# A change to a kernel

A Trainium2 kernel in Tile. Each change is traced through the code before it is run; then its result is given, and at the end why.

## The inputs

From the reference program:

~~~python
D_MODEL = 1024
BATCH = 1
SEQ = 1024
DEPTH = 1
HEAD_DIM = 64
A_Q_HEADS = 8
A_KV_HEADS = 2
A_WIDTH = A_Q_HEADS * HEAD_DIM
A_KV_WIDTH = A_KV_HEADS * HEAD_DIM
WINDOW = 128
BLOCK = 128
B_WIDTH = 256
B_BLOCKS = 4
B_BLOCK_DIM = B_WIDTH // B_BLOCKS
CONV_WIDTH = 4
LRU_C = 8.0
C_HEADS = 4
C_WIDTH = C_HEADS * HEAD_DIM
DECAY_RANK = 32
AICL_RANK = 32
VRES_RANK = 16
C_SHIFT_WIDTH = 3 * C_WIDTH + DECAY_RANK + AICL_RANK
GN_EPS = 64e-5
D_MIX = A_WIDTH + B_WIDTH + C_WIDTH
SPLIT_SIZES = (A_WIDTH, A_KV_WIDTH, A_KV_WIDTH, A_WIDTH,
               B_WIDTH, B_WIDTH,
               C_SHIFT_WIDTH, C_WIDTH)
D_IN = sum(SPLIT_SIZES)
LN_EPS = 1e-5
ALPHA = (2 * DEPTH) ** 0.25
BETA = (8 * DEPTH) ** -0.25
_first_inputs = first_inputs
_narrow_inputs = first_inputs
DEPTH_2 = 2
N_A = DEPTH_2 // 2
N_B = DEPTH_2 - N_A
N_META = 16
POOL_WINDOWS = (2, 4, 8, 16)
N_POOL_GROUPS = len(POOL_WINDOWS)
POOL_GROUP_DIM = D_MODEL // N_POOL_GROUPS
N_HEADS = 8
QK_NOPE_DIM = 128
def setup_inputs(seed=0):
    out = dict(first_inputs(seed))
    for name, value in second_inputs(seed + 1).items():
        if name != "x":
            out[name + "_2"] = value
    return out
def setup_inputs(seed=0):
    import zlib
    import numpy as np
    out = dict(_drawn_inputs(seed))
    spreads = {}
    factors = {'attn_sinks': 3.326,
     'meta_tokens_2': 3.48,
     'a_norm_2': 3.158,
     'a_scale_2': 3.119,
     'b_norm_2': 8.0,
     'b_q_norm_2': 8.0,
     'kv_norm_2': 8.0,
     'kv_lat_norm_2': 8.0,
     'router_g_bias_2': 22.047,
     'router_e_bias_2': 6.861}
    for name, (base, spread) in spreads.items():
        noise = np.random.default_rng([zlib.crc32(name.encode()), seed]).standard_normal(out[name].shape)
        drawn = base * np.exp(spread * noise) if base else spread * noise
        out[name] = __import__('jax').numpy.asarray(drawn.astype(out[name].dtype))
    for name, factor in factors.items():
        out[name] = (out[name] * factor).astype(out[name].dtype)
    return out
~~~

## The kernel

This version passes the check below. Parts that the changes do not touch are left out, as marked.

~~~python
import itertools
import numpy as np
from contextlib import ExitStack
import concourse.bacc as bacc
import concourse.bass as bass
import concourse.tile as tile
from concourse import mybir
from concourse._compat import with_exitstack
from concourse.bass_utils import run_bass_kernel_spmd
F32 = mybir.dt.float32
F32R = mybir.dt.float32r
BF16 = mybir.dt.bfloat16
I32 = mybir.dt.int32
AF = mybir.ActivationFunctionType
ALU = mybir.AluOpType
AX = mybir.AxisListType
PSUM = bass.MemoryType.PSUM
DRAM = bass.MemoryType.DRAM
D = 1024
S = 1024
NMETA = 16
L = S + NMETA
NT = 9
NE = 32
FE = 256
BIG = 1048576.0
EPS = 1e-6
def rows_of(i):
    return NMETA if i == 0 else 128
def tok0(i):
    return 0 if i == 0 else NMETA + 128 * (i - 1)
# ... lines 32 to 38 stand in the diff
    c = {}
    c["ident"] = np.eye(128, dtype=f)
    c["upper"] = (p[:, None] < p[None, :]).astype(f)
    tok = np.zeros((128, 2, NT), f)
    for i in range(NT):
        tok[:, 0, i] = tok0(i) + p + 1
        tok[:, 1, i] = tok0(i) + p + 1 - NMETA
    c["tok1"] = tok.reshape(128, 2 * NT)
    valid = np.ones((128, 2, NT), f)
    valid[NMETA:, 0, 0] = 0
    valid[:, 1, 0] = 0
    c["valid"] = valid.reshape(128, 2 * NT)
    c["iota"] = np.broadcast_to(p.astype(f), (128, 128)).copy()
    return {"ident": c["ident"], "base": np.concatenate([c[n] for n, _ in BASE_CONST], 1)}
def packed(a):
    cols = lambda x: x.reshape(-1, 128).T
    v = {}
# ... lines 56 to 62 stand in the diff
    v["sink"] = np.broadcast_to(a["attn_sinks"][0], (128, 8))
    o = {"vec": np.ascontiguousarray(np.concatenate([v[n] for n, _ in VECTORS], 1))}
    gw = np.zeros((128, 2, 2, 128), np.float32)
    for g, n in enumerate(("lru_wa", "lru_wx")):
        for b in range(4):
            r = slice((b % 2) * 64, (b % 2) * 64 + 64)
            gw[r, g, b // 2, r] = a[n][0, b]
    o["gw"] = gw
    w2 = np.stack([a["rwkv_w2"][0], a["rwkv_a2"][0]], 1)
    o["w2"] = np.ascontiguousarray(np.concatenate([w2] * 3, 0))
    return o
def moe_rows(lay):
    return (L, 0) if lay == 0 else (S, NMETA)
class Ctx:
    pass
def setup(K, ctx, cst):
    nc, tc = K.nc, K.tc
    K.const = ctx.enter_context(tc.tile_pool(name="const", bufs=1))
    K.small = K.moec = K.work = K.wring = None
    K.dram = ctx.enter_context(tc.tile_pool(name="dram", bufs=1, space=DRAM))
    K.ident = K.const.tile([128, 128], F32, name="ident")
    nc.scalar.dma_start(K.ident, cst["ident"])
    vec = K.const.tile([128, sum(n for _, n in VECTORS)], F32, name="vec")
    nc.scalar.dma_start(vec, K.A["vec"])
    K.vec = {}
    o = 0
    for name, n in VECTORS:
        K.vec[name] = vec[:, o:o + n]
        o += n
    K.vec["conv_w"] = K.vec["conv_w"].rearrange("p (q w) -> p q w", q=2)
# ... lines 93 to 98 left out
    K.upper_b = K.const.tile([128, 128], BF16, name="upper_b")
    nc.vector.tensor_copy(K.upper_b, K.upper)
    K.ones_b = K.const.tile([128, 128], BF16, name="ones_b")
    nc.vector.memset(K.ones_b, 1.0)
    K.mhalf = K.const.tile([128, 1], F32, name="mhalf")
    nc.vector.memset(K.mhalf, -0.5)
    K.rank8 = K.const.tile([128, 8], F32, name="rank8")
    nc.vector.tensor_scalar(K.rank8, K.iota[:, 0:8], -1.0, 8.0, op0=ALU.mult, op1=ALU.add)
    K.rank4 = K.rank8[:, 4:8]
    K.hn_d = [K.dram.tile([moe_rows(l)[0], D], F32, name=f"hn_d{l}") for l in range(2)]
    K.y_d = [K.dram.tile([2 * moe_rows(l)[0], D], F32, name=f"y_d{l}") for l in range(2)]
CH = 32
NCH = S // CH
HC = 0.5 * float(np.exp(-0.5))
# ... lines 113 to 115 left out
def first_constants():
# ... lines 117 to 120 left out
    sm = np.ones((128, 256), f)
    sm[:, ::CH] = 0
    c["scanm"] = sm
# ... lines 124 to 142 left out
def split(nc, src, hi, lo, scale=None):
    if scale is None:
        nc.scalar.activation(hi, src, AF.Copy)
    else:
        nc.scalar.activation(hi, src, AF.Copy, scale=scale)
    if scale is None:
        nc.vector.tensor_tensor(lo, src, hi.bitcast(F32), op=ALU.subtract)
    else:
        nc.vector.scalar_tensor_tensor(lo, src, scale, hi.bitcast(F32), op0=ALU.mult, op1=ALU.subtract)
class First:
    def __init__(f, K, cst):
        f.K = K
        nc, tc, A = K.nc, K.tc, K.A
        f.nc, f.tc, f.A = nc, tc, A
# ... lines 157 to 165 left out
        v = f.v = K.vec
# ... lines 167 to 172 left out
        nc.scalar.activation(sp[:, 0, :], sp[:, 0, :], AF.Exp, scale=-1.0)
# ... lines 174 to 185 left out
    def load_x(f):
        nc, K = f.nc, f.K
        f.xT = (f.arena[:, 0:8192].rearrange("p (j t) -> p j t", j=8).bitcast(F32R),
                f.arena[:, 8192:16384].rearrange("p (j t) -> p j t", j=8).bitcast(F32R))
        for i in range(8):
            x = f.io.tile([128, D], F32, name="x_in", tag="x_in", bufs=2)
            nc.sync.dma_start(x, f.A["x"][0, i * 128:(i + 1) * 128, :])
            for a in range(2):
                tp = f.ps.tile([128, 4, 128], F32, name="tpx", tag=("tpp", "yt")[a])
# ... lines 195 to 198 left out
    def mtile(f, cols, sink, eng=None):
        nc, K = f.nc, f.K
        m = sum(n for _, n in cols)
        raw = f.wp.tile([128, 8, 128], F32, name="wraw", tag="wraw", bufs=1)
# ... lines 203 to 218 left out
        nc, K, v = f.nc, f.K, f.v
# ... lines 220 to 226 left out
            nc.vector.scalar_tensor_tensor(xs[:m], d[:m], v["mu"][:m, mucol:mucol + 1], cs[:m, 1:S + 1], op0=ALU.mult,
                                           op1=ALU.add)
# ... lines 229 to 243 left out
    def low_rank(f, B, x3):
        nc, v = f.nc, f.v
        w3 = B.tile([96, 2, 256], F32R, name="w3", bufs=1)
        raw = B.tile([96, 2, 256], F32, name="w2", bufs=1)
# ... lines 248 to 263 left out
    def prep(f, P, u):
        nc, K, v = f.nc, f.K, f.v
        ts = slice(u * 256, (u + 1) * 256)
        W = [128, 2, 256]
        T = lambda n, b=1: P.tile(W, F32, name="p_" + n, tag="p_" + n, bufs=b)
# ... lines 269 to 278 left out
        tt, stt, gt = nc.vector.tensor_tensor, nc.vector.scalar_tensor_tensor, nc.gpsimd.tensor_tensor
# ... lines 280 to 287 left out
        tt(kk, kk, sq, op=ALU.mult)
        t = P.tile(W, F32, name="p_t", tag="p_w", bufs=3)
        stt(t, a, -1.0, bc("rwkv_ka"), op0=ALU.add, op1=ALU.mult)
        stt(k, t, 1.0, k, op0=ALU.add, op1=ALU.mult)
        tt(a, kk, a, op=ALU.mult)
        gt(t, r, bc("rwkv_rk"), op=ALU.mult)
        gt(t, t, k, op=ALU.mult)
# ... lines 295 to 297 left out
        stt(fl(bon), ps, 0.5, fl(vv), op0=ALU.mult, op1=ALU.mult)
# ... lines 299 to 303 left out
        gt(sg, Ls, sg, op=ALU.subtract)
        nc.scalar.activation(e, sg, AF.Exp, scale=-HC)
# ... lines 306 to 308 left out
        nc.scalar.activation(e2, Ls, AF.Exp, scale=-HC)
        nc.gpsimd.tensor_copy(f.pc[:, :, u * 8:(u + 1) * 8], e2[:, :, CH - 1::CH])
        gt(r, r, e2, op=ALU.mult)
        nc.scalar.dma_start(dr(f.d_op, 3, 4)[:, 0], r)
        e3 = P.tile(W, F32, name="p_e3", tag="p_w", bufs=3)
        nc.scalar.activation(e3, Ls, AF.Exp, scale=HC)
        tt(a, a, e3, op=ALU.mult)
        nc.scalar.dma_start(dr(f.d_op, 0, 1)[:, 0], a)
        gt(k, k, e3, op=ALU.mult)
# ... lines 318 to 355 left out
    def chain_load(f, R, g):
# ... lines 357 to 359 left out
        sh = lambda i: f.d_op[i, :, ts].rearrange("(q p) t -> p q t", p=128)
# ... lines 361 to 383 left out
    def chain(f, R, g, c, L):
        nc, K, v = f.nc, f.K, f.v
        bk, ar, vb, zb = f.bk[g % 2]
        ars, bon, yall = L
        if True:
            st = f.ps.tile([128, 512], F32, name="rs", tag="rs")
# ... lines 390 to 401 left out
            X = R.tile([128, 2, 64], F32, name="X", tag="X", bufs=2)
# ... lines 403 to 438 left out
    def chain_out(f, R, g, L):
        nc, K, v = f.nc, f.K, f.v
        ars, bon, yall = L
        ts = slice(g * 128, (g + 1) * 128)
        W = [128, 4, 64]
# ... lines 444 to 446 left out
        nc.vector.tensor_tensor(yall, yall, mean.to_broadcast(W), op=ALU.subtract)
# ... lines 448 to 453 left out
        nc.vector.tensor_tensor(yall, yall, var.to_broadcast(W), op=ALU.mult)
# ... lines 455 to 466 left out
    def gate(f, cols, m, eng=None):
        nc = f.nc
        def sink(h, ps):
# ... lines 470 to 473 left out
    def lru(f, P):
        nc, K, v = f.nc, f.K, f.v
        stt = nc.vector.scalar_tensor_tensor
        gw = P.tile([128, 2, 2, 128], F32, name="gw", bufs=1)
        nc.scalar.dma_start(gw, f.A["gw"])
        for q in range(2):
# ... lines 480 to 484 left out
            for h in range(2):
                t0 = h * 512
                T = lambda n, b=1: P.tile([128, 512], F32, name="u_" + n, tag="u_" + n, bufs=b)
# ... lines 488 to 513 left out
    def swa_kv(f, P):
        nc, K = f.nc, f.K
# ... lines 516 to 518 left out
        def vsink(h, ps):
            t = f.wp.tile([128, 512], F32, name="vch", tag="st", bufs=1)
            nc.scalar.activation(t, ps, AF.Copy)
            tp = f.ps.tile([128, 4, 128], F32, name="tpv", tag="tpp")
# ... lines 523 to 531 left out
    def swa_block(f, P, m, n, qT):
        nc, K, v = f.nc, f.K, f.v
# ... lines 534 to 537 left out
        sm = P.tile([128, 5, 2], F32, name="sm", tag="sm", bufs=3)
        for g in range(2):
# ... lines 540 to 544 left out
            nc.vector.tensor_tensor_reduce(s[:, g, k0:], sc[:, g, k0:], f.cst["maskw"][:, k0:], 1.0, v["sink"][:, hd:hd + 1],
                                           ALU.add, ALU.max, sm[:, 0, g:g + 1])
        sk = v["sink"][:, m::4]
        nc.vector.tensor_tensor(sm[:, 1, :], sk, sm[:, 0, :], op=ALU.subtract)
        nc.vector.tensor_scalar(sm[:, 0, :], sm[:, 0, :], -1.0, None, op0=ALU.mult)
        nc.scalar.activation(sm[:, 1, :], sm[:, 1, :], AF.Exp)
        for g in range(2):
            nc.scalar.activation(s[:, g, k0:], s[:, g, k0:], AF.Exp, bias=sm[:, 0, g:g + 1], accum_out=sm[:, 2, g:g + 1])
        nc.vector.tensor_tensor(sm[:, 2, :], sm[:, 2, :], sm[:, 1, :], op=ALU.add)
        nc.vector.reciprocal(sm[:, 3, :], sm[:, 2, :])
        tp = f.ps.tile([128, 2, 2, 128], F32, name="tpp", tag="tpp")
        b0 = k0 // 128
        for g in range(2):
            for b in range(b0, 2):
                nc.tensor.transpose(tp[:, g, b, :], s[:, g, b * 128:(b + 1) * 128], K.ident)
        pT = P.tile([128, 2, 2, 128], F32, name="pT", tag="pT", bufs=2)
        nc.scalar.activation(pT[:, :, b0:], tp[:, :, b0:], AF.Copy)
# ... lines 562 to 568 left out
        nc.vector.tensor_tensor(ob, o, sm[:, 3, :, None].to_broadcast([128, 2, 64]), op=ALU.mult)
        nc.tensor.transpose(f.oo[:, 1, n % 2], ob.rearrange("p g d -> p (g d)"), K.ident)
# ... lines 571 to 573 left out
    def out_weights(f):
# ... lines 575 to 577 left out
        for j in range(8):
            raw = f.wp.tile([128, D], F32, name="woraw", tag="wraw", bufs=1)
            if j < 4:
                nc.sync.dma_start(raw[0:64], wo[j * 64:j * 64 + 64, :])
                nc.sync.dma_start(raw[64:128], wo[256 + j * 64:256 + j * 64 + 64, :])
            else:
                nc.sync.dma_start(raw, wo[j * 128:(j + 1) * 128, :])
            split(nc, raw, f.whi[:, j, :], f.wlo[:, j, :])
    def out_proj(f, P, h):
        nc, K, A = f.nc, f.K, f.A
        whi, wlo = f.whi, f.wlo
        g = P.tile([128, 2, D], F32, name="lng", bufs=1)
        nc.scalar.dma_start(g[:, 0, :], A["ln_g"][0][None, :].to_broadcast([128, D]))
        nc.scalar.dma_start(g[:, 1, :], A["ln_b"][0][None, :].to_broadcast([128, D]))
        for i in range(8):
# ... lines 593 to 597 left out
            for c in range(2):
                cs = slice(c * 512, c * 512 + 512)
                ps = f.ps.tile([128, 512], F32, name="po", tag="acc", bufs=2)
# ... lines 601 to 610 left out
            nc.vector.tensor_scalar(x, x, mv[:, 0:1], mv[:, 3:4], op0=ALU.subtract, op1=ALU.mult)
            nc.gpsimd.tensor_tensor(x, x, g[:, 0, :], op=ALU.mult)
            nc.gpsimd.tensor_tensor(x, x, g[:, 1, :], op=ALU.add)
    def run(f, ctx):
        nc, tc, K = f.nc, f.tc, f.K
        with ExitStack() as st:
# ... lines 617 to 622 left out
            f.pc = yp.tile([128, 2, NCH], F32, name="pc", bufs=1)
            gates = [([(C_GB + q * 128, 128)], 4 + q) for q in range(2)] + [([(C_GC + q * 128, 128)], 6 + q) for q in range(2)]
            gates += [([(C_GA + m * 64, 64), (C_GA + 256 + m * 64, 64)], m) for m in range(4)]
            with pool("bk", "right") as R0:
                f.chain_init(R0)
                with pool("Dp") as Dp:
                    with pool("B") as B:
                        f.io = B
                        f.load_x()
                        f.c_cols(B)
# ... lines 633 to 637 left out
                    for cols, m in gates[:2]:
                        f.gate(cols, m, nc.gpsimd)
                    f.lru(Dp)
                for cols, m in gates[2:4]:
                    f.gate(cols, m, nc.gpsimd)
                with pool("Ep", "right") as P, pool("Fp") as R:
                    prev = None
                    for g in range(8):
                        L = f.chain_load(R, g)
                        for c in range(4):
                            f.chain(R, g, c, L)
                            if prev and c == 1:
                                f.chain_out(R, g - 1, prev)
                        prev = L
                    f.chain_out(R, 7, prev)
                    f.swa_kv(P)
                    for m in range(4):
                        f.gate(*gates[4 + m])
# ... lines 656 to 660 left out
            h = [hp.tile([128, D], F32, name=f"h{i}") for i in range(NT)]
            with pool("Op") as P:
                f.out_proj(P, h)
        return h
def first_max(K, v, n, rank, out, tag):
    nc = K.nc
    m = K.small.tile([128, NT, 1], F32, name="fm", tag=tag + "m", bufs=1)
    nc.vector.tensor_reduce(m, v, AX.X, ALU.max)
    eq = K.small.tile([128, NT, n], F32, name="fe", tag=tag + "e", bufs=1)
    nc.vector.tensor_tensor(eq, v, m.to_broadcast([128, NT, n]), op=ALU.is_equal)
    nc.vector.tensor_tensor(eq, eq, rank[:, None, :].to_broadcast([128, NT, n]), op=ALU.mult)
    k = K.small.tile([128, NT, 1], F32, name="fk", tag=tag + "k", bufs=1)
    nc.vector.tensor_reduce(k, eq, AX.X, ALU.max)
    nc.vector.tensor_tensor(out, eq, k.to_broadcast([128, NT, n]), op=ALU.is_equal)
    return m
# ... lines 676 to 683 stand in the diff
    g = P.tile([128, D], F32, name="fg", bufs=1)
    nc.scalar.dma_start(g, A["ffn_norm_2"][lay][None, :].to_broadcast([128, D]))
    lg = K.moec.tile([128, NT, 36], F32, name="lg", bufs=1)
    nc.vector.memset(lg[:, 0, :], 0.0)
    return wr, rb, g, lg
def moe_front(K, lay, P, i, x, C):
    nc = K.nc
# ... lines 691 to 781 stand in the diff
    nc.vector.tensor_scalar(z, ps[:, 0:64], 0.0, BIG, op0=ALU.is_equal, op1=ALU.mult)
    tab = P.tile([128, 2, 32], I32, name="tab", bufs=1)
    nc.vector.scalar_tensor_tensor(tab.rearrange("p a e -> p (a e)"), ps[:, 0:64], -1.0, z, op0=ALU.add, op1=ALU.add)
    return tab
def load_expert(K, lay, e):
    nc, A = K.nc, K.A
    gu = K.wring.tile([128, 2, 8, FE], F32, name="wgu", tag="gu", bufs=2)
    wd = K.wring.tile([128, 2, D], F32, name="wd", tag="wd", bufs=3)
    if isinstance(e, int):
        ws = [A[n][lay, e] for n in ("w_gate_2", "w_up_2", "w_down_2")]
        pats = ("(p j) f -> p j f", "(j p) d -> p j d")
    else:
        ws = [A[n][lay][bass.ds(e, 1)] for n in ("w_gate_2", "w_up_2", "w_down_2")]
        pats = ("o (p j) f -> p (o j) f", "o (j p) d -> p (o j) d")
    for q in range(2):
        nc.sync.dma_start(gu[:, q], ws[q].rearrange(pats[0], j=8))
    nc.sync.dma_start(wd, ws[2].rearrange(pats[1], j=2))
    return gu, wd
def halves(K, src):
    r = []
    for n in ("whi", "wlo"):
        t = K.work.tile([128, 1024], F32R, name=n, tag=n, bufs=4)
        r.append(t.rearrange("p (a b c) -> p a b c", a=src.shape[1], b=src.shape[2]))
    split(K.nc, src, r[0], r[1])
    return r
def expert(K, lay, w, src, dst, xg, y_d):
    nc = K.nc
    gu, wd = w
    nc.gpsimd.indirect_dma_start(out=xg, out_offset=None, in_=K.hn_d[lay],
                                 in_offset=bass.IndirectOffsetOnAxis(ap=src, axis=0),
                                 bounds_check=moe_rows(lay)[0] - 1, oob_is_err=False)
    xT = [K.work.tile([128, 8, 128], F32R, name=n, tag=n, bufs=2) for n in ("xThi", "xTlo")]
    for a in range(2):
        tp = K.ps_t.tile([128, 4, 128], F32, name="tp", tag="tp")
        for j in range(4):
            nc.tensor.transpose(tp[:, j, :], xg[:, (4 * a + j) * 128:(4 * a + j + 1) * 128], K.ident)
        split(nc, tp, xT[0][:, 4 * a:4 * a + 4, :], xT[1][:, 4 * a:4 * a + 4, :])
    pg = K.ps_m.tile([128, 2, FE], F32, name="pg", tag="pg")
    for b in range(4):
        hi, lo = halves(K, gu[:, :, 2 * b:2 * b + 2, :])
        for i in range(2):
            j = 2 * b + i
            mm3(nc, pg, (xT[0][:, j, :], xT[1][:, j, :]), (hi[:, :, i, :], lo[:, :, i, :]), start=j == 0, stop=j == 7)
    sg = K.work.tile([128, FE], F32, name="sg", tag="sg", bufs=2)
    nc.scalar.activation(sg, pg[:, 0, :], AF.Silu)
    hh = K.work.tile([128, FE], F32, name="hh", tag="hh", bufs=2)
    nc.vector.tensor_tensor(hh, sg, pg[:, 1, :], op=ALU.mult)
    th = K.ps_a.tile([128, 4, 128], F32, name="th", tag="acc")
    for j in range(2):
        nc.tensor.transpose(th[:, j, :], hh[:, j * 128:(j + 1) * 128], K.ident)
    hT = [K.work.tile([128, 2, 128], F32R, name=n, tag=n, bufs=2) for n in ("hhhi", "hhlo")]
    split(nc, th[:, 0:2, :], hT[0], hT[1])
    y = K.work.tile([128, D], F32, name="ye", tag="ye", bufs=2)
    py = K.ps_m.tile([128, 2, 512], F32, name="py", tag="py", bufs=1)
    for j in range(2):
        hi, lo = halves(K, wd[:, j:j + 1, :].rearrange("p o (q d) -> p o q d", q=2))
        for q in range(2):
            mm3(nc, py[:, q], (hT[0][:, j, :], hT[1][:, j, :]), (hi[:, 0, q, :], lo[:, 0, q, :]), start=j == 0, stop=j == 1)
    nc.scalar.activation(y, py.rearrange("p q d -> p (q d)"), AF.Copy)
    st = nc.gpsimd.indirect_dma_start(out=y_d, out_offset=bass.IndirectOffsetOnAxis(ap=dst, axis=0),
                                      in_=y, in_offset=None, bounds_check=2 * moe_rows(lay)[0] - 1, oob_is_err=False)
# ... lines 843 to 867 stand in the diff
    y_d = K.y_d[lay]
    n = moe_rows(lay)
    yv = y_d.rearrange("(j t) d -> t j d", j=2)
    for i in range(lay, NT):
        r = rows_of(i)
        y = P.tile([128, 2, D], F32, name="yc", tag="yc", bufs=K.ybufs)
        t0 = tok0(i) - n[1]
        nc.sync.dma_start(y[:r], yv[t0:t0 + r])
        for j in range(2):
            nc.vector.scalar_tensor_tensor(h[i][:r], y[:r, j], gate[:r, i, j:j + 1], h[i][:r], op0=ALU.mult, op1=ALU.add)
        yield i
def moe_more(K, lay, R, y_d):
    nc, tc = K.nc, K.tc
    n = nc.values_load(R["cnt"][0:1, 0:1], min_val=0, max_val=L)
    with tc.If(n > 128):
        nblk = (n + 127) // 128
        with K.pool("mov") as K.small:
            pos = K.small.tile([128, 2, NT], F32, name="pos2", bufs=1)
            nc.vector.tensor_copy(pos, R["pos"])
            with tc.For_i(1, nblk, 1) as b:
                nc.vector.tensor_scalar(pos, pos, -128.0, None, op0=ALU.add)
                tab = slot_table(K, R, pos, K.small)
                with tc.For_i(0, NE, 1) as e:
                    K.scat = []
                    w = load_expert(K, lay, e)
                    sd = K.small.tile([128, 2], I32, name="sd", bufs=1)
                    nc.vector.tensor_copy(sd[:, 0:1], tab[:, 0, bass.ds(e, 1)])
                    nc.vector.tensor_copy(sd[:, 1:2], tab[:, 1, bass.ds(e, 1)])
                    expert(K, lay, w, sd[:, 0:1], sd[:, 1:2], K.xg[0], y_d)
WIN = (2, 4, 8, 16)
ASCALE = float((128 + 64) ** -0.5)
def second_constants():
# ... lines 900 to 919 left out
    pos = np.arange(L).astype(f)
    inv = (np.float64(10000.0) ** (-(np.arange(0, 64, 2) / 64.0))).astype(f)
    ang = pos[:, None] * inv[None, :]
# ... lines 923 to 932 left out
    rq[0:64] = cs[NMETA:, q].T
    rq[64:96], rq[96:128] = -sn[NMETA:].T, sn[NMETA:].T
# ... lines 935 to 944 left out
    return ss[:rows, 2:3]
def bcast_row(K, P, src, name, n=D):
    t = P.tile([128, n], F32, name=name, bufs=1)
    K.nc.scalar.dma_start(t, src[None, :].to_broadcast([128, n]))
    return t
def load_const(K, P, cst, names):
    o = {}
    for n in names:
        t = P.tile(list(cst[n].shape), F32, name="c" + n, bufs=1)
        K.nc.scalar.dma_start(t, cst[n])
        o[n] = t
    return o
def pool_mixer(K, P, cst, h, then):
    nc, A = K.nc, K.A
    C = load_const(K, P, cst, ("band", "halo", "band0"))
# ... lines 960 to 966 stand in the diff
    nc.vector.tensor_tensor(raw, raw, s4, op=ALU.mult)
    w = [P.tile([128, 4, 2, 256], F32R, name=n, bufs=1) for n in ("awhi", "awlo")]
    split(nc, raw, w[0], w[1])
    hn = []
    for i in range(NT):
        r = rows_of(i)
        rs = rstd(K, P, h[i][:r], r, D, "a")
        t = P.tile([128, D], F32, name="hna", tag="hna", bufs=3)
        nc.vector.scalar_tensor_tensor(t[:r], h[i][:r], rs, g[:r], op0=ALU.mult, op1=ALU.mult)
        hn.append(t)
        pp = [P.tile([128, 8, 128], F32R, name=n, tag=n, bufs=2) for n in ("pphi", "pplo")]
        for a in range(2):
            ps = K.ps_t.tile([128, 4, 128], F32, name="pb", tag="tp")
            for b in range(4):
# ... lines 981 to 983 left out
                band = C["band0"][:, q, 0:16] if i == 0 else C["band"][:, q, :]
                nc.tensor.matmul(ps[:, b, :r], lhsT=t[:r, cs], rhs=band, start=True, stop=i == 0)
                if i == 1:
                    nc.tensor.matmul(ps[:, b, :16], lhsT=hn[0][:16, cs], rhs=C["band0"][:, q, 16:32], start=False, stop=True)
                elif i > 1:
                    nc.tensor.matmul(ps[:, b, :16], lhsT=hn[i - 1][:, cs], rhs=C["halo"][:, q, :], start=False, stop=True)
            split(nc, ps[:, :, :r], pp[0][:, 4 * a:4 * a + 4, :r], pp[1][:, 4 * a:4 * a + 4, :r])
        for a in range(2):
            ps = K.ps_a.tile([128, 512], F32, name="pa", tag="acc")
            for b in range(2):
                q = 2 * a + b
                for j in range(2):
                    mm3(nc, ps[:r, b * 256:(b + 1) * 256], (pp[0][:, 2 * q + j, :r], pp[1][:, 2 * q + j, :r]),
# ... lines 997 to 1000 left out
class Mla:
    def __init__(m, K, cst):
        m.K, m.cst = K, cst
        m.nc, m.A = K.nc, K.A
        m.oT_d = K.dram.tile([8, 128, S], F32, name="oT_d")
        m.h_d = K.dram.tile([S, D], F32, name="h_d")
        v = m.v = K.vec
# ... lines 1008 to 1013 left out
    def gained(m, P, src, k, n, gain, name, bufs=1):
        nc = m.nc
        raw = P.tile([128, k, n], F32, name=name + "r", tag=name + "r", bufs=bufs)
        nc.sync.dma_start(raw, src)
        w = [P.tile([128, k, n], F32R, name=name + x, tag=name + x, bufs=bufs) for x in ("hi", "lo")]
        for j in range(k):
            split(nc, raw[:, j], w[0][:, j], w[1][:, j], scale=gain[:, j:j + 1])
        return w
    def rope_op(m, P, ps, r, i, nh, out, tag):
        nc = m.nc
        c = m.rope[:r, i, 0][:, None, :].to_broadcast([r, nh, 64])
# ... lines 1025 to 1027 left out
        for a in range(2):
            s = m.rope[:r, i, 1, 32 * a:32 * a + 32][:, None, :].to_broadcast([r, nh, 32])
            nc.vector.tensor_tensor(w[:r, :, 32 * a:32 * a + 32], ps[:, :, 32 - 32 * a:64 - 32 * a], s, op=ALU.mult)
        sh = [r, nh, 2, 64]
        nc.vector.tensor_tensor(out, u[:r][:, :, None, :].to_broadcast(sh), w[:r][:, :, None, :].to_broadcast(sh), op=ALU.add)
    def front_weights(m, P):
        nc, K, A, v = m.nc, m.K, m.A, m.v
        m.wf = []
        for src, c, gain in ((A["w_dkv_2"], 320, v["kv_norm_2"]), (A["b_w_dq_2"][0], 384, v["b_norm_2"])):
            hi, lo = (P.tile([128, 8, c], F32R, name=f"wf{n}{c}", bufs=1) for n in ("hi", "lo"))
            for j in range(8):
                raw = P.tile([128, 384], F32, name="wfr", tag="wfr", bufs=4)
                nc.gpsimd.dma_start(raw[:, :c], src[j * 128:(j + 1) * 128, :])
                split(nc, raw[:, :c], hi[:, j], lo[:, j], scale=gain[:, j:j + 1])
            m.wf.append((hi, lo))
    def front(m, P, h, tiles):
        nc, K, A, v = m.nc, m.K, m.A, m.v
        m.rope = load_const(K, P, m.cst, ("rope",))["rope"]
        wkv, wq = m.wf
        for i in tiles:
# ... lines 1048 to 1050 left out
            rs = rstd(K, P, x[:r], r, D, "f")
# ... lines 1052 to 1054 left out
            nc.vector.tensor_scalar(hs[:r], x[:r], rs, None, op0=ALU.mult)
            hT = [P.tile([128, 8, 128], F32R, name=n, tag=n, bufs=2) for n in ("hThi", "hTlo")]
            for a in range(2):
                tp = K.ps_t.tile([128, 4, 128], F32, name="tph", tag="tp")
                for j in range(4):
                    nc.tensor.transpose(tp[:, j, :r], hs[:r, (4 * a + j) * 128:(4 * a + j + 1) * 128], K.ident[:r, :r])
                split(nc, tp[:, :, :r], hT[0][:, 4 * a:4 * a + 4, :r], hT[1][:, 4 * a:4 * a + 4, :r])
            c = K.ps_a.tile([128, 512], F32, name="pc", tag="acc")
            for j in range(8):
                mm3(nc, c[:r, :320], (hT[0][:, j, :r], hT[1][:, j, :r]), (wkv[0][:, j, :], wkv[1][:, j, :]),
# ... lines 1065 to 1070 left out
            tp = K.ps_f.tile([128, 4, 128], F32, name="tpc", tag="t")
            for j in range(2):
                nc.tensor.transpose(tp[:, j, :r], cn[:r, j * 128:(j + 1) * 128], K.ident[:r, :r])
            nc.tensor.transpose(tp[:, 2, :r], kr[:r].rearrange("p a b d -> p (a b d)"), K.ident[:r, :r])
            ts = slice(t0, t0 + r)
            split(nc, tp[:, 0:2, :r], m.ckT[0][:, :, ts], m.ckT[1][:, :, ts])
            nc.scalar.activation(m.kr1[:, ts], tp[:, 2, :r], AF.Copy)
            nc.vector.tensor_tensor(m.krl[:, ts], tp[0:64, 2, :r], m.kr1[0:64, ts].bitcast(F32), op=ALU.subtract)
            if i == 0:
                continue
            cq = K.ps_f.tile([128, 512], F32, name="pq", tag="q")
            for j in range(8):
                mm3(nc, cq[:, :384], (hT[0][:, j, :], hT[1][:, j, :]), (wq[0][:, j, :], wq[1][:, j, :]),
# ... lines 1084 to 1087 left out
            tp = K.ps_f.tile([128, 4, 128], F32, name="tpq", tag="t")
            for j in range(3):
                nc.tensor.transpose(tp[:, j, :], qn[:, j * 128:(j + 1) * 128], K.ident)
            ts = slice((i - 1) * 128, i * 128)
            split(nc, tp[:, 0:3, :], m.cqT[0][:, :, ts], m.cqT[1][:, :, ts])
    def k_proj(m, P, hd):
        nc, K = m.nc, m.K
        w = m.gained(P, m.A["w_uk_2"].rearrange("(j p) h d -> p j h d", p=128)[:, :, hd, :], 2, 128, m.v["kv_lat_norm_2"], "uk")
# ... lines 1096 to 1103 left out
    def q_weights(m, P, hd):
        nc, A = m.nc, m.A
        src = A["b_w_uq_2"][0].rearrange("(j p) h d -> p j h d", p=128)[:, :, hd, :]
        raw = P.tile([128, 3, 192], F32, name="uq", tag="uq", bufs=1)
# ... lines 1108 to 1116 left out
        nc, K = m.nc, m.K
# ... lines 1118 to 1127 left out
        nc, K = m.nc, m.K
# ... lines 1129 to 1143 left out
    def v_proj(m, P, pr, tiles, part=None):
        nc, K = m.nc, m.K
# ... lines 1146 to 1161 left out
        nc, K, A, v = m.nc, m.K, m.A, m.v
# ... lines 1163 to 1198 left out
    def values(m, P, hd, p, vt, pT):
        nc, K = m.nc, m.K
        po = K.ps_a.tile([128, 512], F32, name="po", tag="acc")
        last = 2 * p + 2
        order = [0, last] + list(range(1, last))
# ... lines 1204 to 1210 left out
        nc.scalar.activation(o, po[:, :256], AF.Copy)
        nc.sync.dma_start(m.oT_d[hd, :, p * 256:(p + 1) * 256], o)
    def softmax(m, P, i, qn, qr, kn, mk, idb, pT, q0):
        nc, K = m.nc, m.K
# ... lines 1215 to 1224 left out
        if i == 8:
            sx = K.ps_a.tile([128, 512], F32, name="sx", tag="acc")
            parts.append(sx[:, :ch[2]])
# ... lines 1228 to 1240 left out
        nc.vector.tensor_reduce(s[:, 0:1], sc[:, 0:two, :ch[0]], AX.XY, ALU.max, negate=True)
        if i == 8:
            nc.vector.tensor_reduce(s[:, 1:2], parts[2], AX.X, ALU.max, negate=True)
            nc.vector.tensor_tensor(s[:, 0:1], s[:, 0:1], s[:, 1:2], op=ALU.min)
        n2 = two * ch[0]
        nc.scalar.activation(pw[:, 0:n2].rearrange("p (c w) -> p c w", c=two), sc[:, 0:two, :ch[0]], AF.Exp, bias=s[:, 0:1],
                             accum_out=s[:, 2:3])
        if i == 8:
            nc.scalar.activation(pw[:, n2:n], parts[2], AF.Exp, bias=s[:, 0:1], accum_out=s[:, 3:4])
            nc.vector.tensor_tensor(s[:, 2:3], s[:, 2:3], s[:, 3:4], op=ALU.add)
        nc.vector.reciprocal(s[:, 4:5], s[:, 2:3])
        nc.vector.tensor_scalar(pw[:, :n], pw[:, :n], s[:, 4:5], None, op0=ALU.mult)
        for j0 in range(0, i + 1, 4):
            j1 = min(j0 + 4, i + 1)
            tp = K.ps_t.tile([128, 4, 128], F32, name="tpP", tag="tp")
            for j in range(j0, j1):
                nc.tensor.transpose(tp[:, j - j0, :], pw[:, tok0(j):tok0(j) + 128], K.ident)
            split(nc, tp[:, :j1 - j0, :], pT[0][:, j0:j1, q0:q0 + 128], pT[1][:, j0:j1, q0:q0 + 128])
    def out_proj(m, P, h, then):
        nc, K, A = m.nc, m.K, m.A
        w = []
        for j in range(8):
            raw = P.tile([128, D], F32, name="woraw", tag="woraw", bufs=2)
            nc.gpsimd.dma_start(raw, A["b_w_o_2"][0][j * 128:(j + 1) * 128, :])
            w.append([P.tile([128, D], F32R, name=f"wo{n}{j}", bufs=1) for n in ("hi", "lo")])
            split(nc, raw, w[j][0], w[j][1])
        for i in range(8):
# ... lines 1268 to 1274 left out
            for c in range(2):
                cs = slice(c * 512, c * 512 + 512)
                ps = K.ps_a.tile([128, 512], F32, name="po2", tag="acc")
# ... lines 1278 to 1281 left out
def final_norm(K, P, h, out, tiles):
    nc = K.nc
    g = bcast_row(K, P, K.A["final_norm_2"], "fin")
    for i in tiles:
        rs = rstd(K, P, h[i], 128, D, "n")
        o = P.tile([128, D], F32, name="fo", tag="fo", bufs=3)
        nc.vector.scalar_tensor_tensor(o, h[i], rs, g, op0=ALU.mult, op1=ALU.mult)
        nc.sync.dma_start(out[0, (i - 1) * 128:i * 128, :], o)
def second(K, m, cst, h_pool_open, h, out):
    tc, nc = K.tc, K.nc
    pool = K.pool = lambda n, side="left": tc.tile_pool(name=n, bufs=1, side=side, reuse_waits="tile")
    psum = lambda n, b: tc.tile_pool(name=n, bufs=b, space=PSUM, reuse_waits="tile")
    nc.sync.dma_start(h[0][:16], K.A["meta_tokens_2"])
    K.ring = 3
    K.ps_a = K.pctx.enter_context(tc.tile_pool(name="ps_a", bufs=2, space=PSUM, reuse_waits="tile"))
    K.ps_t = K.pctx.enter_context(tc.tile_pool(name="ps_t", bufs=2, space=PSUM, reuse_waits="tile"))
    octx = ExitStack()
    K.ybufs = 2
# ... lines 1300 to 1308 stand in the diff
            m.outputs(O)
            with pool("mf") as P, psum("ps_g", 2) as K.ps_f:
                m.front(P, h, moe_add(K, 0, P, h, gate))
    h_pool_open.close()
    with pool("ma") as P, psum("ps_q", 2) as K.ps_s:
        m.attention(P)
    octx.close()
    with pool("hp2", "right") as H, pool("mc1", "right") as K.moec:
        h = [None] + [H.tile([128, D], F32, name=f"hh{i}", bufs=1) for i in range(1, NT)]
        with pool("mfr", "right") as F, psum("ps_f", 3) as K.ps_f:
            C = moe_consts(K, 1, F)
# ... lines 1320 to 1326 stand in the diff
@with_exitstack
def tile_model(ctx, tc, A, cst, out):
    K = Ctx()
    K.nc, K.tc, K.A = tc.nc, tc, A
    setup(K, ctx, cst)
    m = Mla(K, cst)
    hctx = ExitStack()
    K.pctx = ctx
    with tc.tile_pool(name="c1", bufs=1) as K.c1:
        f = First(K, cst)
        h = f.run(hctx)
    second(K, m, cst, hctx, h, out)
_INS = ["x", "w_in", "w_out", "ln_g", "ln_b", "meta_tokens_2", "a_norm_2", "a_w_2", "a_scale_2", "b_w_dq_2", "b_w_uq_2",
        "b_w_o_2", "w_dkv_2", "w_uk_2", "w_uv_2", "ffn_norm_2", "router_g_2", "router_g_bias_2", "router_e_2",
        "router_e_bias_2", "w_gate_2", "w_up_2", "w_down_2", "final_norm_2"]
def kernel(**inputs):
    nc = bacc.Bacc("TRN2", target_bir_lowering=False, num_devices=1)
    arrays, A, C = {}, {}, {}
    given = {n: np.ascontiguousarray(inputs[n]) for n in _INS}
    given.update(packed({n: np.asarray(a) for n, a in inputs.items()}))
    for name, a in given.items():
        arrays[f"in_{name}"] = a
        A[name] = nc.dram_tensor(f"in_{name}", a.shape, mybir.dt.from_np(a.dtype), kind="ExternalInput").ap()
    cst = dict(constants())
    cst.update(first_constants())
    cst.update(second_constants())
    for name, a in cst.items():
        arrays[f"c_{name}"] = a
        C[name] = nc.dram_tensor(f"c_{name}", a.shape, F32, kind="ExternalInput").ap()
    out = nc.dram_tensor("out", (1, S, D), F32, kind="ExternalOutput").ap()
    with tile.TileContext(nc) as tc:
        tile_model(tc, A, C, out)
    r = run_bass_kernel_spmd(nc, [arrays], core_ids=[0])
    return r.results[0]["out"]
~~~

## The check

Each version is built for the chip and then run in the instruction-level simulator with its race detector on. The run must end, and the outputs must be finite and agree with the reference within bounds. A version can fail by a data race, a semaphore race, a deadlock, NaN or inf, wrong values, a read of memory that it has not written, or a refusal by the build. The simulator fills memory that was never written with NaN and refuses most reads of bytes that still belong to an earlier tile. Tile gives a tile its slot at its first write; tiles of one tag take their slots in the order in which the code first writes them, while other ready work may be reordered; a deadlock over slots is found when the kernel is built. The race detector takes semaphore waits and drains, with what follows from them, as order. Queue order serves between TensorE's matmuls and transposes, except in the row-tile case below; on another engine it does not order a compute instruction's write after an earlier compute instruction's read, whatever the distance. It also counts as data races, when nothing orders them, two engines on one PSUM bank and 32-partition quadrant, reads included; two matmuls from different row tiles of one tiling mode into one bank and quadrant; and two Pool instructions in which different Q7 cores both read or both write the same 16 partitions, the cores being counted from each operand's start partition. A wait on an engine's compute instruction covers its earlier compute instructions. Most reads of SBUF or PSUM bytes last written under another tensor's name are refused, padding included.

## Change 1, to the kernel above

~~~diff
--- before.py
+++ after.py
@@ -32,7 +32,7 @@
 BASE_CONST = (("upper", 128), ("tok1", 2 * NT), ("valid", 2 * NT), ("iota", 128))
 VECTORS = (("rwkv_w0", 2), ("rwkv_a0", 2), ("rwkv_kk", 2), ("rwkv_ka", 2), ("rwkv_gn_w", 2), ("rwkv_gn_b", 2), ("conv_b", 2),
            ("lru_ba", 2), ("lru_bx", 2), ("lru_lambda", 2), ("rwkv_rk", 2), ("b_norm_2", 8), ("b_q_norm_2", 3), ("kv_norm_2", 8),
-           ("kv_lat_norm_2", 2), ("conv_w", 8), ("mu", 7), ("sink", 8))
+           ("kv_lat_norm_2", 2), ("ffn_norm_2", 16), ("conv_w", 8), ("mu", 7), ("sink", 8))
 def constants():
     f = np.float32
     p = np.arange(128)
@@ -56,7 +56,7 @@
     for n in ("rwkv_w0", "rwkv_a0", "rwkv_kk", "rwkv_ka", "rwkv_gn_w", "rwkv_gn_b", "conv_b", "lru_ba", "lru_bx", "lru_lambda",
               "rwkv_rk", "b_norm_2", "b_q_norm_2"):
         v[n] = cols(a[n][0])
-    for n in ("kv_norm_2", "kv_lat_norm_2"):
+    for n in ("kv_norm_2", "kv_lat_norm_2", "ffn_norm_2"):
         v[n] = cols(a[n])
     v["conv_w"] = a["conv_w"][0].reshape(4, 2, 128).transpose(2, 1, 0).reshape(128, 8)
     v["mu"] = cols(np.concatenate([a["rwkv_mu"][0], np.zeros(64, np.float32)]))
@@ -676,8 +676,9 @@
 def moe_consts(K, lay, P):
     nc, A = K.nc, K.A
     wr = P.tile([128, 8, 36], F32, name="wr", bufs=1)
-    nc.scalar.dma_start(wr[:, :, 0:4], A["router_g_2"][lay].rearrange("(p j) e -> p j e", j=8))
-    nc.scalar.dma_start(wr[:, :, 4:36], A["router_e_2"][lay].rearrange("(p j) e -> p j e", j=8))
+    nc.scalar.dma_start(wr[:, :, 0:4], A["router_g_2"][lay].rearrange("(j p) e -> p j e", p=128))
+    nc.scalar.dma_start(wr[:, :, 4:36], A["router_e_2"][lay].rearrange("(j p) e -> p j e", p=128))
+    nc.vector.tensor_tensor(wr, wr, K.vec["ffn_norm_2"][:, 8 * lay:8 * lay + 8, None].to_broadcast([128, 8, 36]), op=ALU.mult)
     rb = P.tile([128, 36], F32, name="rb", bufs=1)
     nc.scalar.dma_start(rb[:, 0:4], A["router_g_bias_2"][lay][None, :].to_broadcast([128, 4]))
     nc.scalar.dma_start(rb[:, 4:36], A["router_e_bias_2"][lay][None, :].to_broadcast([128, 32]))
@@ -691,91 +692,92 @@
     wr, rb, g, lg = C
     r = rows_of(i)
     t0 = tok0(i) - moe_rows(lay)[1]
+    hT = P.tile([128, 8, 128], F32, name="hT", tag="hT", bufs=2)
+    for a in range(2):
+        tp = K.ps_f.tile([128, 4, 128], F32, name="tp", tag="f")
+        for j in range(4):
+            nc.tensor.transpose(tp[:, j, :r], x[:r, (4 * a + j) * 128:(4 * a + j + 1) * 128], K.ident[:r, :r])
+        nc.scalar.activation(hT[:, 4 * a:4 * a + 4, :r], tp[:, :, :r], AF.Copy)
     rs = rstd(K, P, x[:r], r, D, "m")
+    pl = K.ps_f.tile([128, 512], F32, name="pl", tag="f")
+    for j in range(8):
+        nc.tensor.matmul(pl[:r, 0:36], lhsT=hT[:, j, :r], rhs=wr[:, j, :], start=j == 0, stop=j == 7)
+    nc.vector.scalar_tensor_tensor(lg[:r, i, :], pl[:r, 0:36], rs, rb[:r], op0=ALU.mult, op1=ALU.add)
     hn = P.tile([128, D], F32, name="hn", tag="hn", bufs=2)
     nc.vector.scalar_tensor_tensor(
         hn[:r].rearrange("t (j p) -> t p j", j=8), x[:r].rearrange("t (p j) -> t p j", j=8), rs,
         g[:r].rearrange("t (p j) -> t p j", j=8), op0=ALU.mult, op1=ALU.mult)
     nc.sync.dma_start(K.hn_d[lay][t0:t0 + r, :], hn[:r])
-    hT = P.tile([128, 8, 128], F32, name="hT", tag="hT", bufs=2)
-    for a in range(2):
-        tp = K.ps_f.tile([128, 4, 128], F32, name="tp", tag="f")
-        for j in range(4):
-            nc.tensor.transpose(tp[:, j, :r], hn[:r, (4 * a + j) * 128:(4 * a + j + 1) * 128], K.ident[:r, :r])
-        nc.scalar.activation(hT[:, 4 * a:4 * a + 4, :r], tp[:, :, :r], AF.Copy)
-    pl = K.ps_f.tile([128, 512], F32, name="pl", tag="f")
-    for j in range(8):
-        nc.tensor.matmul(pl[:r, 0:36], lhsT=hT[:, j, :r], rhs=wr[:, j, :], start=j == 0, stop=j == 7)
-    nc.vector.tensor_tensor(lg[:r, i, :], pl[:r, 0:36], rb[:r], op=ALU.add)
 def moe_route(K, lay, lg):
     nc = K.nc
     sm, mc = K.small, K.moec
-    B = lambda ap, sh: ap.to_broadcast(sh)
-    goh = sm.tile([128, NT, 4], F32, name="goh", bufs=1)
+    T = lambda n, sh, p=sm, dt=F32: p.tile([128] + sh, dt, name=n, bufs=1)
+    tt, stt, gt = nc.vector.tensor_tensor, nc.vector.scalar_tensor_tensor, nc.gpsimd.tensor_tensor
+    goh = T("goh", [NT, 4])
     gm = first_max(K, lg[:, :, 0:4], 4, K.rank4, goh, "g")
-    e4 = sm.tile([128, NT, 4], F32, name="e4", bufs=1)
-    nc.vector.tensor_tensor(e4, lg[:, :, 0:4], B(gm, [128, NT, 4]), op=ALU.subtract)
-    nc.scalar.activation(e4, e4, AF.Exp)
-    s4 = sm.tile([128, NT, 1], F32, name="s4", bufs=1)
-    nc.vector.tensor_reduce(s4, e4, AX.X, ALU.add)
-    pr = sm.tile([128, NT, 8, 4], F32, name="pr", bufs=1)
-    nc.vector.tensor_tensor(pr, lg[:, :, 4:36].rearrange("p t (g e) -> p t e g", g=4),
-                            goh[:, :, None, :].to_broadcast([128, NT, 8, 4]), op=ALU.mult)
-    sel = sm.tile([128, NT, 8], F32, name="sel", bufs=1)
+    pr, sel = T("pr", [NT, 8, 4]), T("sel", [NT, 8])
+    tt(pr, lg[:, :, 4:36].rearrange("p t (g e) -> p t e g", g=4), goh[:, :, None, :].to_broadcast([128, NT, 8, 4]), op=ALU.mult)
     nc.vector.tensor_reduce(sel[:, :, :, None], pr, AX.X, ALU.add)
-    oh = sm.tile([128, 2, NT, 8], F32, name="oh", bufs=1)
+    gt(goh, goh, K.valid[:, lay * NT:(lay + 1) * NT, None].to_broadcast([128, NT, 4]), op=ALU.mult)
+    oh = T("oh", [2, NT, 8])
     m1 = first_max(K, sel, 8, K.rank8, oh[:, 0], "a")
-    sel2 = sm.tile([128, NT, 8], F32, name="sel2", bufs=1)
-    nc.vector.scalar_tensor_tensor(sel2, oh[:, 0], -3e38, sel, op0=ALU.mult, op1=ALU.add)
+    sel2 = T("sel2", [NT, 8])
+    stt(sel2, oh[:, 0], -3e38, sel, op0=ALU.mult, op1=ALU.add)
     m2 = first_max(K, sel2, 8, K.rank8, oh[:, 1], "b")
-    gate = mc.tile([128, NT, 2], F32, name="gate")
-    d = sm.tile([128, NT, 1], F32, name="gd", bufs=1)
-    nc.vector.tensor_tensor(d, m2, m1, op=ALU.subtract)
-    nc.scalar.activation(d, d, AF.Exp)
-    den = sm.tile([128, NT, 1], F32, name="gden", bufs=1)
-    nc.vector.scalar_tensor_tensor(den, d, 1.0, s4, op0=ALU.add, op1=ALU.mult)
-    nc.vector.reciprocal(gate[:, :, 0:1], den)
-    nc.vector.tensor_tensor(gate[:, :, 1:2], gate[:, :, 0:1], d, op=ALU.mult)
-    nc.vector.tensor_tensor(goh, goh, K.valid[:, lay * NT:(lay + 1) * NT, None].to_broadcast([128, NT, 4]), op=ALU.mult)
-    eo = K.tabs.tile([128, 2, NT, 32], F32, name="eo", bufs=1)
-    for j in range(2):
-        nc.vector.tensor_tensor(
-            eo[:, j].rearrange("p t (g e) -> p t g e", g=4), goh[:, :, :, None].to_broadcast([128, NT, 4, 8]),
-            oh[:, j][:, :, None, :].to_broadcast([128, NT, 4, 8]), op=ALU.mult)
-    both = sm.tile([128, NT, 32], BF16, name="both", bufs=1)
-    nc.vector.tensor_tensor(both, eo[:, 0], eo[:, 1], op=ALU.add)
-    pre = sm.tile([128, NT + 1, 32], BF16, name="pre", bufs=1)
-    nc.vector.memset(pre[:, 0, :], 0.0)
-    for i in range(NT):
-        nc.vector.tensor_tensor(pre[:, i + 1, :], pre[:, i, :], both[:, i, :], op=ALU.add)
+    gb = goh[:, :, :, None].to_broadcast([128, NT, 4, 8])
+    top2 = T("top2", [NT, 8])
+    tt(top2, oh[:, 0], oh[:, 1], op=ALU.add)
+    both = T("both", [NT, 32], dt=BF16)
+    tt(both.rearrange("p t (g e) -> p t g e", g=4), gb, top2[:, :, None, :].to_broadcast([128, NT, 4, 8]), op=ALU.mult)
     pp = K.ps_a.tile([128, 512], F32, name="pp", tag="acc")
     nc.tensor.matmul(pp[:, 0:NT * 32], lhsT=K.upper_b, rhs=both.rearrange("p t e -> p (t e)"), start=True, stop=False)
-    nc.tensor.matmul(pp[:, 0:NT * 32], lhsT=K.ones_b, rhs=pre[:, 0:NT, :].rearrange("p t e -> p (t e)"),
-                     start=False, stop=True)
-    pos = K.tabs.tile([128, 2, NT], F32, name="pos", bufs=1)
+    for k in range(1, NT):
+        nc.tensor.matmul(pp[:, k * 32:NT * 32], lhsT=K.ones_b, rhs=both[:, 0:NT - k, :].rearrange("p t e -> p (t e)"),
+                         start=False, stop=k == NT - 1)
+    pc = K.ps_a.tile([128, 512], F32, name="pc", tag="acc")
+    for k in range(NT):
+        nc.tensor.matmul(pc[:, 0:32], lhsT=K.ones_b, rhs=both[:, k, :], start=k == 0, stop=k == NT - 1)
+    eo = T("eo", [2, NT, 32], K.tabs)
     for j in range(2):
-        t = sm.tile([128, NT, 32], F32, name="pt", bufs=1)
-        nc.vector.tensor_tensor(t, pp[:, 0:NT * 32].rearrange("p (t e) -> p t e", e=32), eo[:, j], op=ALU.mult)
+        (tt if j == 0 else gt)(eo[:, j].rearrange("p t (g e) -> p t g e", g=4), gb,
+                               oh[:, j][:, :, None, :].to_broadcast([128, NT, 4, 8]), op=ALU.mult)
+    rhs = T("srhs", [2, NT, 2, 32], K.tabs)
+    for j in range(2):
+        row = K.tok1[:, lay * NT:(lay + 1) * NT]
+        for a in range(2):
+            if a and j:
+                off = T("off", [NT])
+                nc.gpsimd.tensor_scalar(off, row, float(moe_rows(lay)[0]), None, op0=ALU.add)
+                row = off
+            gt(rhs[:, j, :, a, :], eo[:, j], row[:, :, None].to_broadcast([128, NT, 32]), op=ALU.mult)
+    pos = T("pos", [2, NT], K.tabs)
+    for j in range(2):
+        t = T("pt", [NT, 32])
+        tt(t, pp[:, 0:NT * 32].rearrange("p (t e) -> p t e", e=32), eo[:, j], op=ALU.mult)
         nc.vector.tensor_reduce(pos[:, j, :, None], t, AX.X, ALU.add)
-    pc = K.ps_a.tile([128, 512], F32, name="pc", tag="acc")
-    nc.tensor.matmul(pc[:, 0:32], lhsT=K.ones_b, rhs=pre[:, NT, :], start=True, stop=True)
-    cnt = K.tabs.tile([128, 1], F32, name="cnt", bufs=1)
+    cnt, cnti = T("cnt", [1], K.tabs), T("cnti", [1], K.tabs, I32)
+    R = dict(pos=pos, rhs=rhs, cnt=cnti)
+    R["tab"] = slot_table(K, R, pos, K.tabs)
     nc.vector.tensor_reduce(cnt, pc[:, 0:32], AX.X, ALU.max)
-    cnti = K.tabs.tile([128, 1], I32, name="cnti", bufs=1)
     nc.vector.tensor_copy(cnti, cnt)
-    rhs = K.tabs.tile([128, 2, NT, 2, 32], F32, name="srhs", bufs=1)
-    for j in range(2):
-        nc.vector.tensor_tensor(rhs[:, j, :, 0, :], eo[:, j], K.tok1[:, lay * NT:(lay + 1) * NT, None].to_broadcast([128, NT, 32]), op=ALU.mult)
-        nc.vector.scalar_tensor_tensor(rhs[:, j, :, 1, :], eo[:, j], float(j * moe_rows(lay)[0]), rhs[:, j, :, 0, :], op0=ALU.mult,
-                                       op1=ALU.add)
-    return dict(gate=gate, pos=pos, rhs=rhs, cnt=cnti)
+    e4, s4, d, den = T("e4", [NT, 4]), T("s4", [NT, 1]), T("gd", [NT, 1]), T("gden", [NT, 1])
+    gate = R["gate"] = mc.tile([128, NT, 2], F32, name="gate")
+    tt(e4, lg[:, :, 0:4], gm.to_broadcast([128, NT, 4]), op=ALU.subtract)
+    nc.scalar.activation(e4, e4, AF.Exp)
+    nc.vector.tensor_reduce(s4, e4, AX.X, ALU.add)
+    tt(d, m2, m1, op=ALU.subtract)
+    nc.scalar.activation(d, d, AF.Exp)
+    stt(den, d, 1.0, s4, op0=ALU.add, op1=ALU.mult)
+    nc.vector.reciprocal(gate[:, :, 0:1], den)
+    tt(gate[:, :, 1:2], gate[:, :, 0:1], d, op=ALU.mult)
+    return R
 def slot_table(K, R, pos, P):
     nc = K.nc
     ps = K.ps_a.tile([128, 512], F32, name="pst", tag="acc")
-    for i in range(NT):
-        for j in range(2):
-            oh = K.small.tile([128, 128], F32, name="poh", tag="poh", bufs=4)
-            nc.vector.tensor_scalar(oh, K.iota, pos[:, j, i:i + 1], None, op0=ALU.is_equal)
+    for j in range(2):
+        for i in range(NT):
+            oh = K.small.tile([128, 128], F32, name="poh", tag="poh", bufs=6)
+            (nc.gpsimd if i % 3 == 2 else nc.vector).tensor_scalar(oh, K.iota, pos[:, j, i:i + 1], None, op0=ALU.is_equal)
             nc.tensor.matmul(ps[:, 0:64], lhsT=oh, rhs=R["rhs"][:, j, i].rearrange("p a e -> p (a e)"),
                              start=(i == 0 and j == 0), stop=(i == NT - 1 and j == 1))
     z = K.small.tile([128, 64], F32, name="tz", tag="tz", bufs=1)
@@ -843,25 +845,30 @@
     for o in K.scat:
         K.tc.declare_no_dep(st.ins, o.ins, reason="other rows")
     K.scat.append(st)
-def moe_experts(K, lay, lg):
+AHEAD = 2
+def moe_experts(K, lay, lg, ahead):
     nc, tc = K.nc, K.tc
     pool = K.pool
     y_d = K.y_d[lay]
     with pool("mtab") as K.tabs:
         with pool("mrt") as K.small:
             R = moe_route(K, lay, lg)
-            tab = slot_table(K, R, R["pos"], K.tabs)
+            tab = R["tab"]
         with pool("mexp") as K.work, tc.tile_pool(name="ps_m", bufs=2, space=PSUM, reuse_waits="tile") as K.ps_m:
             K.xg = []
             for b in range(2):
                 t = K.work.tile([128, D], F32, name=f"xg{b}", bufs=1)
                 nc.gpsimd.memset(t, 0.0)
                 K.xg.append(t)
-            moe_more(K, lay, R, y_d)
             K.scat = []
+            w = list(ahead)
             for e in range(NE):
-                w = load_expert(K, lay, e)
-                expert(K, lay, w, tab[:, 0, e:e + 1], tab[:, 1, e:e + 1], K.xg[e % 2], y_d)
+                if e == NE - len(ahead):
+                    moe_more(K, lay, R, y_d)
+                    K.scat = []
+                expert(K, lay, w[e], tab[:, 0, e:e + 1], tab[:, 1, e:e + 1], K.xg[e % 2], y_d)
+                if len(w) < NE:
+                    w.append(load_expert(K, lay, len(w)))
     return R["gate"]
 def moe_add(K, lay, P, h, gate):
     nc = K.nc
@@ -960,7 +967,7 @@
     g = bcast_row(K, P, A["a_norm_2"][0], "an")
     sc = P.tile([128, D], F32, name="asc", tag="hna", bufs=3)
     nc.scalar.dma_start(sc, A["a_scale_2"][0][None, :].to_broadcast([128, D]))
-    raw = K.wring.tile([128, 2, D], F32, name="awraw", tag="wd", bufs=3)
+    raw = P.tile([128, 2, D], F32, name="awraw", bufs=1)
     raw = raw.rearrange("p a (b d) -> p (a b) d", d=256).rearrange("p (g j) d -> p g j d", g=4)
     nc.sync.dma_start(raw, A["a_w_2"][0].rearrange("g (j p) d -> p g j d", p=128))
     s4 = sc.rearrange("p (g d) -> p g d", g=4)[:, :, None, :].to_broadcast([128, 4, 2, 256])
@@ -1300,9 +1307,10 @@
     with pool("mc0", "right") as K.moec:
         with pool("wr0", "right") as K.wring:
             with pool("pm") as P, psum("ps_f", 3) as K.ps_f:
+                ahead = [load_expert(K, 0, e) for e in range(AHEAD)]
                 C = moe_consts(K, 0, P)
                 pool_mixer(K, P, cst, h, lambda i: moe_front(K, 0, P, i, h[i], C))
-            gate = moe_experts(K, 0, C[3])
+            gate = moe_experts(K, 0, C[3], ahead)
         with pool("fw", "right") as P:
             m.front_weights(P)
             O = octx.enter_context(pool("mo"))
@@ -1320,7 +1328,7 @@
             with pool("mw") as P:
                 m.out_proj(P, h, lambda i: moe_front(K, 1, F, i, h[i], C))
         with pool("wr1", "right") as K.wring:
-            gate = moe_experts(K, 1, C[3])
+            gate = moe_experts(K, 1, C[3], [load_expert(K, 1, e) for e in range(AHEAD)])
         K.ybufs = 4
         with pool("fn") as P:
             final_norm(K, P, h, out, moe_add(K, 1, P, h, gate))
~~~

### Trace

1. The diff, hunk by hunk.
- VECTORS/`packed`: `vec` gains 16 columns of `ffn_norm_2`.
- `moe_consts`: `wr` [128,8,36] is loaded as "(j p)" and multiplied by the norm gain.
- `moe_front`: transposes take raw `x`; the logit step scales by `rs`; `hn` is written later. PSUM tag "f".
- `moe_route`: some work goes to Pool; `pre` is dropped in favour of shifted matmuls into `pp`; `pc` sums nine tiles; `slot_table` is called inside; gates come last. Tag "acc", 2 buffers.
- `slot_table`: j is outer; `poh` has 6 buffers, every third on Pool.
- `moe_experts`: weights are loaded ahead (`AHEAD = 2`); `moe_more` moves to `e == NE - len(ahead)`. Tags "gu" (2), "wd" (3), tiles `xg`.
- `pool_mixer`: `awraw` moves from tag "wd" to pool P.
- `second`: `ahead` is loaded under "pm" for layer 0 and in "wr1" for layer 1.

2. Does the gain column match the rows of `wr`? `cols(x)` is `x.reshape(-1, 128).T`; the (2,1024) array gives 16 columns, column 8·lay+j at partition p being element 128·j+p. `wr` by "(j p)" holds the same row. `hT[:, j]` is the transpose of `x` columns j·128 to j·128+127, hence the same channel. Then logits = rs·(x·(g·wr)) + rb, the earlier value. The multiply is VectorE, SBUF only, over bytes written by the two loads. It closes.

3. Are short rows handled? At i=0, r=16: the transposes write `tp[:, j, :16]`, the copy reads `:16`, the matmul reads `hT[:, j, :16]` and writes `pl[:16, 0:36]`. Nothing wider is read. `lg[:, 0, :]` was zeroed, and only 16 rows are rewritten. For j=0..7 start and stop bracket one group in one bank. The fused op reads one PSUM input plus SBUF `rb`, which VectorE allows. `hn` keeps its (p j) to (j p) permutation, matching "(p j) f" in `load_expert`. It closes.

4. Do the shifted matmuls give the same prefix? With k=1, columns 32..287 receive `both` tiles 0..7; with k=8, columns 256..287 receive tile 0. Tile 4 receives tiles 3,2,1,0 over k=1..4. Tile 0 receives only `upper_b`. The first matmul has start over all 288 columns, so later ones add. `pc` adds nine tiles, as `pre[:, NT]` did. `both` is masked through `goh`, which Pool masks after `pr` has read the unmasked form. Values 0 and 1 are exact in BF16. Equal.

5. Does "acc" with two buffers stall in `moe_route`? `pp` and `pc` take the two slots; `pst` needs `pp`'s slot, whose last readers are the two `tt(t, pp...)`, written before `slot_table`. `pc` is read afterwards by `tensor_reduce(cnt...)`, which needs nothing from `pst`. No cycle.

6. Are the Pool operands legal? `eo`, `rhs`, `off`, `goh`, `iota`, `poh` are SBUF; no Pool instruction names `ps`, `pp` or `pc`. The Trainium skill says GpSimd cannot reach PSUM, and nothing here does. `off` = tok1 + rows gives eo·(tok1+rows) for j=1, the previous sum. `rhs` is fully written (j,a = 0,1) before `slot_table` reads `R["rhs"]`; the order of the 18 matmuls keeps start on the first and stop on the last.

7. `awraw` in P: 8 KiB per partition is added to "pm", `vec` adds 64 bytes, two extra `poh` add 1 KiB. The sides' totals include omitted lines, so no sum is formed. It does remove an "awraw" claim on "wd".

8. How many weight tiles are live as the loop runs? `w = list(ahead)` starts with experts 0 and 1, so both "gu" slots are held. e=0: expert 0 reads slot 0, then `load_expert(2)` takes slot 0 after those reads. e=15: expert 15, then load 17 takes 15's slot. e=28: load 30 goes to slot 0. e=29: `len(w)` is 31, load 31 goes to slot 1. So on arriving at e=30, len(w)=32, and slots 0 and 1 hold weights 30 and 31, neither yet read. The ordinary pipeline is sound: each load follows the reads that free its slot.

9. What does `moe_more` need at e=30? Inside its `For_i` it runs `w = load_expert(K, lay, e)`, which requests another `K.wring.tile(... tag="gu", bufs=2)`. Its first write follows those of 30 and 31 in code order, so it needs slot 0 or slot 1 to be freed. Slot 0 is released when all accessors of weight 30 are done: `halves(K, gu[...])` in `expert(30)`, printed after the `moe_more` call; slot 1 waits in the same way for `expert(31)`. "wd" with 3 buffers has one free slot, so "gu" alone binds.

10. Could `expert(30)` run ahead of the If block and free the slot? Everything inside the If is one scheduling unit. `expert(30)` gathers into `K.xg[30 % 2]` = `xg[0]`, and the block's `expert(...)` gathers into and reads `K.xg[0]`; the later gather into it must come after the block. Its matmuls need `xT` from that `xg[0]`. The hi/lo splits of `gu` alone do not need `xg`, but they use "whi"/"wlo" with 4 buffers, and those tags are also first-written in the block earlier in code: the block's tiles come first in tag order and cannot be written until its `gu` arrives. So the readers of weights 30 and 31 cannot precede the block, while the block waits for a slot from them.

11. Does the runtime condition save it, the If being untaken when `n <= 128`? Slots are assigned as the block is scheduled at build, whatever `n` is. In the earlier code `moe_more` ran before any expert load, with both "gu" slots releasable; here they are held. Layer 1 has the same shape with "wr1". The cycle is fixed in the code.

12. `K.scat` is reset inside `moe_more` and again after it, so scatters after it keep their order against the block's scatters; `cnt` is read by `values_load` after `cnti` is written. No further fault there.

13. Weighing: routing algebra, PSUM slots and Pool operands close. The space growth cannot be totalled and remains a small risk. The "gu" request in `moe_more` with both buffers held by weights 30 and 31 is a cycle on every schedule, to be met when layer 0's experts are scheduled at build. The forecast is a deadlock over slots.

Verdict before the run: it deadlocks (chance of passing: 5 in 100).

### Result

The version deadlocked.

~~~text
DeadlockException: Deadlock detected!
Tile wgu_9861 (needed by I-9751, BassTileConditionalBlock from kernel.py::889) is waiting for a slot of tag 'gu' of pool 'wr0' (bufs=2); all of that tag's slots are held by wgu_9630, wgu_9732.
If the tiles on a line above must be live at the same time, raise bufs= for their tag or give some of them another tag.
  line 1365, in kernel: with tile.TileContext(nc) as tc:
~~~

## Why change 1 failed

Another version passed the same check. Against the failing version:

~~~diff
--- before.py
+++ after.py
@@ -787,7 +787,7 @@
     return tab
 def load_expert(K, lay, e):
     nc, A = K.nc, K.A
-    gu = K.wring.tile([128, 2, 8, FE], F32, name="wgu", tag="gu", bufs=2)
+    gu = K.wring.tile([128, 2, 8, FE], F32, name="wgu", tag="gu", bufs=3)
     wd = K.wring.tile([128, 2, D], F32, name="wd", tag="wd", bufs=3)
     if isinstance(e, int):
         ws = [A[n][lay, e] for n in ("w_gate_2", "w_up_2", "w_down_2")]
~~~

The message names the cycle: `wgu_9861`, needed by the conditional block, waits for tag 'gu' of pool 'wr0', whose two slots are held by `wgu_9630` and `wgu_9732`.

The loop starts with `w = list(ahead)`, two experts, and appends one load after each `expert(...)`. After trip 29 `len(w)` is 32, so weights 30 and 31 fill both `bufs=2` slots, unread. The test `if e == NE - len(ahead):` is true at 30, and `moe_more` calls `load_expert` inside its `tc.If`, needing a third tile.

Slot 0 frees only after `expert(30)` has read weight 30, and that call is written after `moe_more`. Tiles of one tag are first written in code order, and the `If` is scheduled as one unit, so the later expert's splits (tags "whi" and "wlo") cannot precede it. The runtime count does not matter: slots are assigned at build.

In the passing kernel `moe_more` ran before any expert load of its layer, so no weight tile was held.

The repair, `tag="gu", bufs=3`, leaves a slot for the block once expert 29's reads end. That cures the cycle, since the body holds one such tile at a time. The rule comes from the message and from Tile's slot order.

On a chip. The build stops while the instructions are being ordered, so no program exists and nothing reaches a chip.

The trace in hindsight. Steps 8 to 10 decided it: weights 30 and 31 occupy both "gu" slots on reaching e=30, and the block needs another before either is read. Recounted: two ahead plus 30 appended makes 32, loads 30 and 31 land in slots 0 and 1, and "wd" with three buffers keeps one free, as step 9 says. The message confirms the tag, the pool and two holders, and the conditional block as waiter.

Step 7 rested on left-out lines for space; the passing version, with a third 16 KiB "gu" buffer, settles that it fits. That pass also settles the routing algebra and Pool operands for the simulator. Layer 1's cycle in "wr1" was not run; step 11 reads the same lines.

To carry over. When loads are moved ahead of a loop, count the tiles of each tag still unread at every other place that allocates from that tag, conditional blocks included, because a block that may not run still needs its slot at build.
